# A change to a kernel

A Trainium2 kernel in raw Bass. Each change is traced through the code before it is run; then its result is given, and at the end why.

## The inputs

From the reference program:

~~~python
D_MODEL = 1024
BATCH = 1
SEQ = 128
DEPTH = 2
DEC_BATCH = 1
DEC_SEQ = 512
PAST_LEN = 128
GRID_W = 64
CHUNK = 128
D_MIX = D_MODEL
D_GMLP = D_MIX // 2
D_MLSTM = D_MIX - D_GMLP
H_GMLP = 4
H_MLSTM = 4
DH = D_MLSTM // H_MLSTM
CONV_K = 3
N_KEYS = 128
N_EXPERTS = N_KEYS * N_KEYS
PEER_HEADS = 8
PEER_TOPK = 16
D_KEY = 256
D_HALF = D_KEY // 2
N_GATES = 4 * H_MLSTM
D_IN = 2 * D_GMLP + 4 * D_MLSTM + N_GATES
SPLITS = [D_GMLP, 2 * D_GMLP, 2 * D_GMLP + 2 * D_MLSTM, 2 * D_GMLP + 3 * D_MLSTM, 2 * D_GMLP + 4 * D_MLSTM]
EPS = 1e-6
kernel_name = 'hybrid_gmlp_mlstm_peer_diffusion_step'
_drawn_inputs = setup_inputs
def setup_inputs(seed: int = 0) -> dict:
    key = jax.random.key(seed)
    ks = jax.random.split(key, 24)
    nrm = lambda k, shape, s: s * jax.random.normal(k, shape, jnp.float32)
    f_off = jnp.linspace(3.0, 6.0, H_MLSTM)
    z_off = jnp.zeros((H_MLSTM,), jnp.float32)
    gate_off = jnp.stack([z_off, f_off, z_off, f_off])
    return {
        'x_prompt': nrm(ks[0], (BATCH, SEQ, D_MODEL), 1.0),
        'x_sample': nrm(ks[1], (DEC_BATCH, DEC_SEQ, D_MODEL), 1.0),
        'state_C': nrm(ks[2], (DEC_BATCH, DEPTH, 2, H_MLSTM, DH, DH), DH ** -0.5),
        'state_n': nrm(ks[3], (DEC_BATCH, DEPTH, 2, H_MLSTM, DH), 1.0),
        'state_m': nrm(ks[4], (DEC_BATCH, DEPTH, 2, H_MLSTM), 0.5),
        'c': nrm(ks[5], (DEC_BATCH, D_MODEL), 1.0),
        'c_ctx': nrm(ks[6], (D_MODEL,), 1.0),
        'w_mod': nrm(ks[7], (DEPTH, D_MODEL, 6 * D_MODEL), 0.5 * D_MODEL ** -0.5),
        'b_mod': nrm(ks[8], (DEPTH, 6 * D_MODEL), 0.02),
        'w_in': nrm(ks[9], (DEPTH, D_MODEL, D_IN), D_MODEL ** -0.5),
        'b_gate': gate_off[None] + nrm(ks[10], (DEPTH, 4, H_MLSTM), 0.1),
        'conv_w': nrm(ks[11], (DEPTH, CONV_K, CONV_K, 2 * D_MLSTM), 0.3),
        'w_s': nrm(ks[12], (DEPTH, H_GMLP, CHUNK, CHUNK), CHUNK ** -0.5),
        'b_s': 1.0 + nrm(ks[13], (DEPTH, H_GMLP, CHUNK), 0.1),
        'mlstm_norm_w': 1.0 + nrm(ks[14], (DEPTH, D_MLSTM), 0.05),
        'w_out': nrm(ks[15], (DEPTH, D_MIX, D_MODEL), D_MIX ** -0.5),
        'peer_wq': nrm(ks[16], (DEPTH, D_MODEL, PEER_HEADS * D_KEY), D_MODEL ** -0.5),
        'peer_keys': nrm(ks[17], (DEPTH, PEER_HEADS, 2, N_KEYS, D_HALF), D_HALF ** -0.5),
        'peer_u': nrm(ks[18], (DEPTH, N_EXPERTS, D_MODEL), D_MODEL ** -0.5),
        'peer_v': nrm(ks[19], (DEPTH, N_EXPERTS, D_MODEL), 0.5),
        'final_norm_w': 1.0 + nrm(ks[20], (D_MODEL,), 0.05),
    }
def setup_inputs(seed=0):
    import zlib
    import numpy as np
    out = dict(_drawn_inputs(seed))
    spreads = {}
    factors = {'state_C': 4.438, 'state_n': 4.2, 'state_m': 6.365, 'mlstm_norm_w': 4.339}
    for name, (base, spread) in spreads.items():
        noise = np.random.default_rng([zlib.crc32(name.encode()), seed]).standard_normal(out[name].shape)
        drawn = base * np.exp(spread * noise) if base else spread * noise
        out[name] = __import__('jax').numpy.asarray(drawn.astype(out[name].dtype))
    for name, factor in factors.items():
        out[name] = (out[name] * factor).astype(out[name].dtype)
    return out
~~~

## The kernel

This version passes the check below. Parts that the changes do not touch are left out, as marked.

~~~python
from contextlib import ExitStack
import concourse.bass as bass
from concourse import mybir
F32 = mybir.dt.float32
U32 = mybir.dt.uint32
ALU = mybir.AluOpType
ACT = mybir.ActivationFunctionType
AX = mybir.AxisListType
P = 128
D = 1024
KD = D // P
SAMPLE_TILES = 4
TILES = SAMPLE_TILES + 1
CTX = TILES - 1
T = TILES * P
NS = SAMPLE_TILES * P
# ... lines 17 to 22 left out
D_G = 512
# ... lines 24 to 26 left out
PH = 8
TOPK = 16
EPS = 1e-6
LOWEST = -3.0e38
DENSE = 3
ND = DENSE * P
GATHERED = (3, 4)
# ... lines 34 to 39 left out
OCT = 8
KEPT = P // 2
GW = NX - KEPT
FIRST_AT, NEXT_AT = 0, 24
SLOTS = 80
HIDDEN = TOPK - P // SHARES
BUNITS = P // PARTS // TOPK
ROUNDS = (0, 1, 1 + BUNITS, 1 + BUNITS + PH, 1 + BUNITS + 2 * PH)
# ... lines 48 to 54 stand in the diff
def up_to(n, share):
    return sum(share[m % 4] for m in range(n))
BY_VECTOR = [2 + OCT - BY_SCALAR[m] - BY_POOL[m] for m in range(4)]
def gathered_done(j):
    begun = HIDDEN + BY_STEP * max(0, min(j, STEADY) - 1)
# ... lines 60 to 77 left out
    def do(self, ins, sem=None):
        sem = self.own if sem is None else sem
        ins.then_inc(sem, 1)
        self.sent[sem.name] = (sem, self.sent.get(sem.name, (sem, 0))[1] + 1)
        return ins
    def settle(self):
        for name, (sem, n) in self.sent.items():
            if self.settled.get(name) != n:
                self.eng.wait_ge(sem, n)
                self.settled[name] = n
def build(nc, io):
    ctx = ExitStack()
    cleared, made = [], {}
    def sb(name, shape, dt=F32):
        return ctx.enter_context(nc.sbuf_tensor(name, shape, dt))
    def sem(name):
        if name not in made:
            made[name] = ctx.enter_context(nc.semaphore(name))
            cleared.append(made[name])
        return made[name]
    with ctx:
        x_res = sb("x_res", [P, TILES, D])
        y_nat = sb("y_nat", [P, TILES, D])
        big = sb("big", [P, 32000])
        gates_area = sb("gates_area", [P, 4480])
# ... lines 103 to 138 left out
        def carve(area, at, *shape, dt=None):
            n = 1
            for s in shape:
                n *= s
            v = area[:, at:at + n]
            if dt is not None:
                v = v.bitcast(dt)
            if len(shape) == 2:
                return v.rearrange("p (a b) -> p a b", a=shape[0])
            if len(shape) == 3:
                return v.rearrange("p (a b c) -> p a b c", a=shape[0], b=shape[1])
            return v
        wm_buf = [carve(big, 13312, KD, D), carve(big, 21504, KD, D)]
        wst = carve(mixw.rearrange("p a b -> p (a b)"), 0, HEADS, P)
        normw = mixw[:, 1, :]
        mrow = carve(big, 29696, 2, D // 4)
        grow = carve(big, 30720, 2 * DEPTH, 2 * P)
        h_t = carve(big, 0, KD, T)
        wq = [carve(big, 5120, KD, D), carve(big, 5120 + 8192, KD, D)]
        w_qk, w_v, w_vs = wq[0], carve(big, 13312, KD, D_G), carve(big, 17408, KD, D_G)
        w_u, w_o = carve(big, 21504, KD, D_G), carve(big, 25600, KD, D_G)
        w_out = carve(big, 21504, KD, D)
        y_flat = y_nat.rearrange("p t d -> p (t d)")
        qk_t = carve(y_flat, 0, KD, T)
        p_w = carve(big, 5120, R, T)
        v_a = carve(big, 10240, TILES, HEADS, VA)
        vs = carve(big, 13312, TILES, D_G)
        ua = carve(big, 15872, TILES, D_G)
        og = carve(big, 18432, TILES, D_G)
        hm = big[:, 20992:21504]
        wv = [carve(big, 29696 + n * 2 * HEADS * VA, HEADS, 2 * VA) for n in range(2)]
        xn = [big[:, 29696 + n * D:29696 + (n + 1) * D] for n in range(2)]
        c_st = [carve(y_flat, 2560, HEADS, 2 * VA), carve(y_flat, 2560 + 2 * HEADS * VA, HEADS, 2 * VA),
                carve(big, 13312, HEADS, 2 * VA), carve(big, 13312 + 2 * HEADS * VA, HEADS, 2 * VA)]
# ... lines 173 to 175 left out
        gate1_b = carve(gates_area, 0, 2, D)
        yT = [carve(gates_area, 2048 + n * D, KD, P) for n in range(2)]
        junk = [kn_area[:, 2064 + n * P:2064 + (n + 1) * P] for n in range(3)] + [gates_area[:, 4096:4096 + P]]
        gate_b = carve(kn_area, 0, 2, D)
        keys_t = carve(kn_area, 0, 2 * PH, N_KEYS)
        def rows(i):
            return gates_area[0:ROWS, i * T:(i + 1) * T]
        g_a, g_lf, g_b, g_m, g_wp, g_em, g_nm = [rows(i) for i in range(7)]
        g_we = g_lf
        exp_idx = carve(gates_area, 0, TILES, P, dt=U32)
        exp_gate = carve(gates_area, T, TILES, P)
        exp_i1 = carve(gates_area, 2 * T, TILES, P)
        exp_i2 = carve(gates_area, 3 * T, TILES, P)
        NB_ = len(GATHERED)
        q_r, q_g = carve(big, 21504, 2, ND), carve(kn_area, 2048, 2, len(GATHERED) * P)
        cut_a = carve(big, 22272, 2, ND)
        top_va = carve(big, 23040, DENSE, 2 * PH, TOPK)
        top_ia = carve(big, 23808, DENSE, 2 * PH, TOPK, dt=U32)
        top_ifa = carve(big, 24576, DENSE, 2 * PH, TOPK)
        cand_a = carve(big, 25344, DENSE, PH, SLOTS)
        cut2_a = carve(big, 27264, DENSE, SLOTS)
# ... lines 197 to 203 stand in the diff
        choice_t = carve(gates_area, 4 * T, 2, 3 * P)
        sc_b = carve(big, 27648, 2, 2 * PH, P)
        sc_4 = h_t[:, :, ND:T]
        mix_flat, wgate_flat = mixw.rearrange("p a b -> p (a b)"), wgate.rearrange("p k g r -> p (k g r)")
        keys_4, pos_4 = carve(gates_area, 0, 1, 2 * PH, TOPK), carve(gates_area, 256, 1, P, dt=U32)
        row_4, col_4, rowf_4 = carve(gates_area, T, 1, P, dt=U32), carve(gates_area, T + P, 1, P, dt=U32), carve(gates_area, T + 2 * P, 1, P)
        top_4, colf_4 = carve(gates_area, 2 * T, 1, 2 * PH, TOPK), carve(gates_area, 2 * T + 256, 1, P)
        index_4, gate_x4 = carve(gates_area, 3 * T, 1, 2 * PH, TOPK, dt=U32), carve(gates_area, 3 * T + 256, 1, P)
        flat_4 = gates_area[:, T:T + P]
        cand_4, cut_4, cut2_4 = carve(mix_flat, 0, 1, PH, SLOTS), carve(mix_flat, 640, 2, P), carve(mix_flat, 896, 1, SLOTS)
        eq_4 = wgate_flat
        u_ring = carve(big, 5120, USLOTS, D)
        v_ring = carve(big, 21504, VSLOTS, D)
        acc = big[:, 29696:30720]
        s_cin = sem("condition_loaded")
        v_s = [big[:, 30720:31744], y_nat[:, 2, :]]
        u_s = [y_nat[:, n, :].rearrange("p (k e) -> p k e", e=P) for n in range(2)]
        gelu_s = [gates_area[:, 2560 + n * NX:2560 + (n + 1) * NX] for n in range(2)]
        h_s = [gates_area[:, 2560 + n * NX:2560 + (n + 1) * NX] for n in (2, 3)]
        g_s = [gates_area[:, 2560 + 4 * NX:2560 + 5 * NX], kn_area[:, 2048:2048 + NX]]
        part_idx = carve(gates_area, 2560 + 5 * NX, 1, P // PARTS, dt=U32)
        part_gate = carve(gates_area, 2560 + 5 * NX + P // PARTS, 1, P // PARTS)
        a_idx = gates_area[:, 2560 + 5 * NX + 2 * P // PARTS:2560 + 5 * NX + 2 * P // PARTS + XA].bitcast(U32)
        a_gate = gates_area[:, 2560 + 5 * NX + 2 * P // PARTS + XA:2560 + 5 * NX + 2 * P // PARTS + 2 * XA]
        y_turned = carve(big, 5120, KD, 2 * P)
# ... lines 229 to 251 left out
        for l in range(DEPTH):
# ... lines 253 to 262 left out
            s_w = [sem(f"w_{n}") for n in ("qk", "v", "vs", "u", "o", "out_a", "out_b", "q0", "q1")]
# ... lines 264 to 288 left out
            s_pe = sem("projections_copied")
# ... lines 290 to 337 left out
            NQK = 3 if first else 4
            U_DONE = (1, 2, 4, 6, 7)
            NPROJ = 4 * TILES
# ... lines 341 to 346 left out
            def mix_sync(sp):
                def mod_weights(j):
                    past = [i for i in range(j) if place[i] == place[j]]
                    for half in range(2):
                        if past:
                            sp.wait_ge(s_wm_used, 2 * past[-1] + half + 1)
                        ks = slice(4 * half, 4 * half + 4)
                        sp.dma_start(wm_buf[place[j]][:, ks, :], wmod[j // 6, j % 6][:, ks, :]).then_inc(s_wm[2 * place[j] + half], 16)
                if first:
                    mod_weights(0)
                    sp.dma_start(x_res[:, 0:SAMPLE_TILES, :], io["x_sample"].rearrange("a (t p) d -> p (a t) d", p=P)).then_inc(s_in, 16)
# ... lines 358 to 361 left out
                sp.dma_start(w_qk, win[:, :, 2 * D_G:4 * D_G]).then_inc(s_w[0], 16)
# ... lines 363 to 366 left out
                sp.dma_start(normw, of("mlstm_norm_w", "a n -> a n").broadcast_to([P, D_G])).then_inc(s_load, 16)
# ... lines 368 to 371 left out
                sp.dma_start(w_v, win[:, :, 4 * D_G:5 * D_G]).then_inc(s_w[1], 16)
                sp.dma_start(w_vs, win[:, :, D_G:2 * D_G]).then_inc(s_w[2], 16)
# ... lines 374 to 377 left out
                sp.dma_start(w_u, win[:, :, 0:D_G]).then_inc(s_w[3], 16)
                sp.dma_start(w_o, win[:, :, 5 * D_G:6 * D_G]).then_inc(s_w[4], 16)
# ... lines 380 to 384 left out
                sp.dma_start(gate1_b.rearrange("p c d -> p (c d)"),
                             gate_rows[2 * l:2 * l + 1].broadcast_to([P, 2 * D])).then_inc(s_grl, 16)
# ... lines 387 to 390 left out
                sp.dma_start(w_out[:, 0:KD // 2, :], io["w_out"][L].rearrange("a (k p) n -> p (a k) n", p=P)[:, 0:KD // 2, :]).then_inc(s_w[5], 16)
                sp.wait_ge(s_mix, HEADS)
                sp.dma_start(both(c_st[3])[:, :, 1, 0:DH], states[:, HEADS:R, :]).then_inc(s_cl, 16)
                sp.wait_ge(s_pp, NPROJ)
                sp.dma_start(w_out[:, KD // 2:KD, :], io["w_out"][L].rearrange("a (k p) n -> p (a k) n", p=P)[:, KD // 2:KD, :]).then_inc(s_w[6], 16)
# ... lines 396 to 403 left out
                sp.dma_start(wq[0], wpq[:, :, 0:D]).then_inc(s_w[7], 16)
                sp.wait_ge(s_yt, 2 * TILES)
                sp.dma_start(wq[1], wpq[:, :, D:2 * D]).then_inc(s_w[8], 16)
# ... lines 407 to 414 left out
            def mix_tensor(pe):
# ... lines 416 to 475 left out
                pe.wait_ge(s_w[0], 16)
# ... lines 477 to 492 left out
                def project(i, w):
                    t = i % TILES
                    if i == 0:
                        pe.wait_ge(s_conv, KD - 1 if first else 5)
                    if i >= 2:
                        pe.wait_ge(s_pe, i - 1)
                    if t == 0:
                        pe.wait_ge(s_w[1 + i // TILES], 16)
                    for k in range(KD):
                        last = pe.matmul(ps[:, i % 2, :], h_t[:, k, t * P:(t + 1) * P], w[:, k, :], start=(k == 0), stop=(k == KD - 1))
                    last.then_inc(s_pp, 1)
# ... lines 504 to 519 left out
                for r in range(R):
                    row = 32 * (r // HEADS) + r % HEADS
                    last = pe.matmul(ps[:, 7, r * TILES:(r + 1) * TILES], ident[0:ROWS, row:row + 1].broadcast_to([ROWS, P]),
# ... lines 523 to 535 left out
                for t in range(TILES):
                    project(TILES + t, w_vs)
# ... lines 538 to 545 left out
                for t in range(TILES):
                    project(2 * TILES + t, w_u)
# ... lines 548 to 552 left out
                for h in range(HEADS):
                    if h >= 2:
                        pe.wait_ge(s_ya, 2 * (h - 1))
                    for a, b in ((0, SAMPLE_TILES), (SAMPLE_TILES, TILES)):
# ... lines 557 to 559 left out
                def chunk_sum(n):
                    c = UO[n]
                    pe.wait_ge(s_wv, n + 1)
                    if n == 0:
                        pe.wait_ge(s_ke, TILES)
                        pe.wait_ge(s_ya, 2 * HEADS)
                    else:
                        pe.wait_ge(s_ue, U_DONE[n - 1])
                    a, b = {0: (0, VA), SAMPLE_TILES - 1: (VA, 2 * VA)}.get(c, (0, 2 * VA))
# ... lines 569 to 577 stand in the diff
                        pe.wait_ge(s_ue, U_DONE[4])
                        pe.wait_ge(s_cs, 1)
                    else:
                        pe.wait_ge(s_ua, n)
                    for i in range(2):
# ... lines 583 to 597 left out
                        if t >= 2:
                            pe.wait_ge(s_hb, 4 * (t - 1))
                    for h in range(HEADS):
                        last = pe.transpose(ps[:, 2 + part, h * P:(h + 1) * P], src[:, t, h * P:(h + 1) * P], ident[:, :])
                    last.then_inc(s_yt, 1)
# ... lines 603 to 615 stand in the diff
                for t in range(TILES):
                    mlstm(t, 0)
# ... lines 618 to 623 stand in the diff
                        out(t - 1, 1)
                    mixed(t, 0, ua)
                    mixed(t, 1, og)
                for half in range(2):
                    out(CTX, half)
# ... lines 629 to 634 left out
            def mix_scalar(act):
# ... lines 636 to 654 left out
                for t in range(TILES + 1 if first else 0):
# ... lines 656 to 658 left out
                    if t >= 1:
                        act.wait_ge(s_rv, t)
                        act.activation(y_nat[:, t - 1, :], x_res[:, t - 1, :], ACT.Identity, scale=stat[:, 1, t - 1:t]).then_inc(s_xn, 1)
# ... lines 662 to 674 left out
                def project(i):
                    phase, t = i // TILES, i % TILES
                    act.wait_ge(s_pp, i + 1)
                    src = ps[:, i % 2, :]
                    if phase == 0:
                        act.activation(v_a[:, t, :, 0:DH], src.rearrange("p (h d) -> p h d", d=DH), ACT.Copy).then_inc(s_pe, 1)
                    else:
                        act.activation((vs, ua, og)[phase - 1][:, t, :], src, ACT.Sigmoid if phase == 3 else ACT.Copy).then_inc(s_pe, 1)
                for n, j in enumerate(JO):
# ... lines 684 to 693 left out
                    if n == KD - 1:
                        project(0)
# ... lines 696 to 699 left out
                act.dma_start(p_w.rearrange("p r t -> p (r t)"),
                              minus_m[R * l:R * (l + 1), :].rearrange("(o r) t -> o (r t)", o=1).broadcast_to([P, R * T])).then_inc(s_nm, 16)
                if first:
                    mod_rows(10)
                project(1)
# ... lines 705 to 709 left out
                project(2)
                if first:
                    mod_rows(NB - 1)
                for t in range(3, TILES):
                    project(t)
                if first:
                    gate_row(2 * DEPTH - 1)
                for t in range(TILES):
                    project(TILES + t)
# ... lines 719 to 725 left out
                project(2 * TILES)
# ... lines 727 to 730 left out
                project(2 * TILES + 1)
                natural_k(2)
                natural_k(3)
                project(2 * TILES + 2)
                natural_k(4)
# ... lines 736 to 742 stand in the diff
                        continue
                    if c < SAMPLE_TILES - 1:
                        act.activation(c_st[c + 1][:, :, 0:VA], ps[:, 4:8, 0:VA], ACT.Copy).then_inc(s_ue, 1)
                    if c > 0:
# ... lines 747 to 769 left out
                for t in range(TILES):
                    if t != CTX:
                        prior(t, 0)
                        prior(t, 1)
                    if t >= 2:
                        act.wait_ge(s_n2, t - 1)
                        norm2_scale(act, t - 2, 2, range(4), s_ha)
                    act.wait_ge(s_m5, t + 1)
# ... lines 778 to 783 stand in the diff
                norm2_scale(act, TILES - 2, 2, range(4), s_ha)
                norm2_rows(CTX)
            def mix_pool(pool):
                if first:
                    lane = Lane(pool, s_const)
# ... lines 789 to 792 left out
                    lane.do(pool.memset(exp_base[:, :], -float(N_EXPERTS)))
# ... lines 794 to 808 left out
                for h in range(HEADS):
                    pool.wait_ge(s_silu, 2 * h + 2)
                    pool.tensor_scalar(qk_t[:, HEADS + h, :], qk_t[:, HEADS + h, :], float(DH) ** -0.5, None, ALU.mult).then_inc(s_kn, 1)
                for n in range(R):
# ... lines 813 to 815 left out
                    pool.tensor_tensor(v, v, cap[:, d:d + 1, :].broadcast_to([P, TILES, P]), ALU.add).then_inc(s_e2, 1)
                pool.wait_ge(s_pe, TILES)
# ... lines 818 to 821 left out
                for n, c in enumerate(UO):
                    if n >= 2:
                        pool.wait_ge(s_u, n - 1)
                    pool.tensor_tensor(both(wv[n % 2]), v_a[:, c, :, :].unsqueeze(2).broadcast_to([P, HEADS, 2, VA]),
                                       cols[:, 3, c, :].rearrange("p (d h) -> p h d", d=2).unsqueeze(3).broadcast_to([P, HEADS, 2, VA]),
                                       ALU.mult).then_inc(s_wv, 1)
                pool.wait_ge(s_load, 16 * 5)
                for t in range(TILES):
                    pool.wait_ge(s_pe, 3 * TILES + t + 1)
                    pool.tensor_tensor(og[:, t, :], og[:, t, :], normw, ALU.mult).then_inc(s_ow, 1)
            def mix_vector(dve):
# ... lines 833 to 877 left out
                def conv(n):
                    j = JO[n]
                    src, dst = pair(n % NQK), qk_t[:, j, :]
# ... lines 881 to 885 left out
                    for tap in range(9):
# ... lines 887 to 889 left out
                        r0, r1 = max(0, -di), rr - max(0, di)
# ... lines 891 to 900 left out
                    dve.engine_nop().then_inc(s_conv, 1)
# ... lines 902 to 954 left out
                dve.engine_nop().then_inc(s_rowx, 1)
# ... lines 956 to 969 left out
                dve.engine_nop().then_inc(s_cc, 1)
                for h in range(HEADS):
                    for d in range(2):
# ... lines 973 to 976 left out
                        dve.tensor_tensor(v, v, cols[:, 0, :, r:r + 1].broadcast_to([P, TILES, P]), ALU.add).then_inc(s_e1, 1)
                    dve.wait_ge(s_sc, h + 1)
                    for d in range(2):
                        r = d * HEADS + h
                        dve.wait_ge(s_e3, 2 * h + d + 1)
                        dve.tensor_tensor(p_w[:, r, :], pair(1)[:, 0:T], p_w[:, r, :], ALU.mult).then_inc(s_p, 1)
                v20 = vs.rearrange("p t (h d) -> p (t h) d", d=DH)
                k20 = og.rearrange("p t (h d) -> p (t h) d", d=DH)
                dve.wait_ge(s_pe, 2 * TILES)
# ... lines 986 to 994 left out
                dve.wait_ge(s_pe, 3 * TILES)
# ... lines 996 to 1024 left out
                dve.engine_nop().then_inc(s_cs, 1)
# ... lines 1026 to 1029 left out
                dve.engine_nop().then_inc(s_cs, 1)
# ... lines 1031 to 1053 left out
                def out(t, half):
                    cnd = 1 if t == CTX else 0
                    sl = slice(half * 512, (half + 1) * 512)
                    dve.wait_ge(s_o5, 2 * t + half + 1)
# ... lines 1058 to 1079 left out
                for t in range(TILES):
# ... lines 1081 to 1102 left out
                    dve.engine_nop().then_inc(s_yb, 1)
# ... lines 1104 to 1113 left out
            own6 = sem("peer_vector_steps")
            s_q = sem("queries")
            s_qe = sem("queries_copied")
            s_s = sem("key_scores")
            s_top = sem("dense_key_scores_read")
            s_sbe = sem("gathered_key_scores_copied")
            s_tv = sem("best_keys_taken")
            s_cd = sem("pairs_added")
# ... lines 1122 to 1127 stand in the diff
            s_am = sem("scaled_one_hots")
            s_oh2 = sem("pool_one_hots")
            s_f = sem("gates_formed")
            s_fe = sem("gates_evacuated")
            s_gst = [sem(f"gates_stored_{n}") for n in range(2)]
# ... lines 1133 to 1142 left out
            s_qs = sem("rows_then_choices_then_share_sums_stored")
# ... lines 1144 to 1147 left out
            NG = len(GATHERED)
            G0 = GATHERED[0]
            SKIPPED = X0 // OCT
            GROUPS = DENSE * (P // OCT) - SKIPPED
            UNIT = [(i, t, u - ROUNDS[i]) for i, t in enumerate((CTX, G0, CTX, G0)) for u in range(ROUNDS[i], ROUNDS[i + 1])]
# ... lines 1153 to 1159 left out
            with nc.Block() as block:
                @block.sync
                def _(sp):
# ... lines 1163 to 1165 left out
                    def store(i, half):
                        t0 = X0 if (i, half) == (0, 0) else 0
                        at = i * P + half * KEPT - X0
                        sp.dma_start(gate_dram[:, :, at + t0:at + KEPT].rearrange("j p t -> p j t"),
                                     gate_s[half][:, :, t0:KEPT]).then_inc(s_gst[half], 16)
# ... lines 1171 to 1178 left out
                    sp.wait_ge(s_nat, NG + 1)
                    sp.dma_start(part_rows[:, :], y_nat[0:X0, 0, :]).then_inc(s_qs, 16)
                    for n in range(NG):
                        sp.dma_start(late_rows[n], y_nat[:, GATHERED[n], :]).then_inc(s_qs, 16)
                    sp.wait_ge(s_qs, 16 * (1 + NG))
                    for t in range(XA):
                        sp.dma_start(y_nat[SHARES * t:SHARES * (t + 1), CTX, :],
                                     part_rows[XB + t:XB + t + 1, :].broadcast_to([SHARES, D])).then_inc(s_qr, 16)
                    for part in range(PARTS):
                        sp.dma_start(y_nat[XB * part:XB * (part + 1), G0, :], part_rows[0:XB, :]).then_inc(s_qr, 16)
                    sp.wait_ge(s_s, 4 * PH)
                    sp.dma_start(gate_b.rearrange("p c d -> p (c d)"),
                                 gate_rows[2 * l + 1:2 * l + 2].broadcast_to([P, 2 * D])).then_inc(s_grl, 16)
                    sp.wait_ge(s_sbe, 2 * PH)
                    sp.dma_start(ctx_scores.rearrange("p (g k) -> p g k", k=P), sc_b[:, 1, :, :]).then_inc(s_qs, 16)
# ... lines 1194 to 1197 left out
                    sp.dma_start(share_idx[:, :], exp_idx[XB:X0, 0, :]).then_inc(s_qs, 16)
                    sp.dma_start(share_gate[:, :], exp_gate[XB:X0, 0, :]).then_inc(s_qs, 16)
# ... lines 1200 to 1203 left out
                    sp.wait_ge(s_qs, 16 * (NG + 4))
                    sp.dma_start(a_idx, share_idx.rearrange("t (s r) -> (t s) r", r=XA)).then_inc(s_qd, 16)
                    sp.dma_start(a_gate, share_gate.rearrange("t (s r) -> (t s) r", r=XA)).then_inc(s_qd, 16)
                    for i in range(DENSE):
                        for half in range(2):
                            if (i, half) == (DENSE - 1, 1):
                                break
                            sp.wait_ge(s_fe, 16 * i + 8 * (half + 1) - SKIPPED)
                            store(i, half)
                    sp.wait_ge(s_gst[0], 16 * DENSE)
                    sp.wait_ge(s_gst[1], 16 * (DENSE - 1))
# ... lines 1215 to 1224 left out
                    else:
                        sp.dma_start(fw, io["final_norm_w"].broadcast_to([P, D])).then_inc(s_in, 16)
                        for n, t in enumerate(TAIL):
                            sp.wait_ge(s_xn, normed + n + 1)
                            dst = io["y_prompt"][0] if t == CTX else io["y_sample"][0, t * P:(t + 1) * P, :]
                            sp.dma_start(dst, y_nat[:, t, :]).then_inc(s_out, 16)
                        sp.wait_ge(s_out, 16 * TILES)
                @block.tensor
                def _(pe):
                    mix_tensor(pe)
                    def natural_rows(n):
                        pe.wait_ge(s_ha, 4 * SAMPLE_TILES + KD)
                        pe.wait_ge(s_hb, 4 * SAMPLE_TILES)
# ... lines 1238 to 1245 left out
                    pe.wait_ge(s_ha, 4 * DENSE)
                    pe.wait_ge(s_hb, 4 * DENSE)
                    for g in range(2 * PH + 1):
                        if g < 2 * PH:
                            if g % PH == 0:
                                pe.wait_ge(s_w[7 + g // PH], 16)
# ... lines 1252 to 1256 left out
                            last.then_inc(s_q, 1)
                        if g >= 1:
                            f = g - 1
                            if f == 0:
                                pe.wait_ge(s_key, 16)
                                pe.wait_ge(s_ha, 4 * SAMPLE_TILES)
                                pe.wait_ge(s_hb, 4 * SAMPLE_TILES)
# ... lines 1264 to 1274 left out
                    def choices(i):
                        if i == 0:
                            pe.wait_ge(s_top, PH)
                            pe.wait_ge(s_rk, 1)
                        else:
                            pe.wait_ge(s_sbe, 2 * PH)
                        for q, src in enumerate((exp_i1, exp_i2, exp_gate)):
                            last = pe.transpose(ps[:, CHOICE_BANK[i], q * P:(q + 1) * P], src[:, i, :], ident[:, :])
                        last.then_inc(s_ft, 1)
                    pe.wait_ge(s_nat, NG + 1)
                    for g in range(2 * PH + 1):
                        if g == CHOICE_AT:
                            choices(0)
                        if g < 2 * PH:
# ... lines 1289 to 1292 left out
                            last.then_inc(s_q, 1)
# ... lines 1294 to 1336 left out
                    pe.wait_ge(s_fe, GROUPS)
# ... lines 1338 to 1359 left out
                def _(act):
                    mix_scalar(act)
                    for g in range(2 * PH):
                        act.wait_ge(s_q, g + 1)
# ... lines 1364 to 1369 left out
                        if g in (4, 6):
                            act.wait_ge(s_back, g // 2 - 1)
                            act.activation(y_nat[:, GATHERED[g // 2 - 2], :], pair(3), ACT.Copy).then_inc(s_nat, 1)
                        if g == 8:
                            act.wait_ge(s_back, NG + 1)
                            act.activation(y_nat[0:X0, 0, :], pair(3)[0:X0, :], ACT.Copy).then_inc(s_nat, 1)
                    def choices(i):
                        act.wait_ge(s_ft, i + 1)
                        act.activation(choice_t[:, i % 2, :], ps[:, CHOICE_BANK[i], 0:3 * P], ACT.Copy).then_inc(s_ce, 1)
                    def scale_hots(n):
                        i, g = (n + SKIPPED) // 16, (n + SKIPPED) % 16
                        act.wait_ge(s_oh, up_to(n, BY_VECTOR) + 1)
                        for tt in range(BY_SCALAR[n % 4]):
                            t = 2 * P + OCT * g + tt
                            act.activation(hot1[:, n % HOTS, tt, :], hot1[:, n % HOTS, tt, :], ACT.Identity,
                                           scale=choice_t[:, i % 2, t:t + 1]).then_inc(s_am, 1)
                    def evacuate(n):
                        i, g = (n + SKIPPED) // 16, (n + SKIPPED) % 16
                        if i:
                            act.wait_ge(s_gst[g // 8], 16 * i)
                        act.wait_ge(s_f, n + 1)
# ... lines 1391 to 1396 stand in the diff
                            act.activation(q_g[:, g % 2, :], ps[:, g % 2, 0:NG * P], ACT.Copy).then_inc(s_qe, 1)
                        if g >= 1:
                            act.wait_ge(s_s, 2 * PH + g)
                            act.activation(sc_b[:, :, g - 1, :], ps[:, 6 + (g - 1) % 2, 0:NG * P].rearrange("p (t k) -> p t k", k=P), ACT.Copy).then_inc(s_sbe, 1)
# ... lines 1401 to 1417 stand in the diff
                        evacuate(n - 1)
                    evacuate(GROUPS - 1)
                    act.wait_ge(s_fe, GROUPS)
                    def kept(j, par):
# ... lines 1422 to 1429 left out
                    for j in range(N_KEYS):
# ... lines 1431 to 1441 left out
                        for q in range(gathered_done(j), gathered_done(j + 1)):
# ... lines 1443 to 1450 left out
                            for n in range(2):
                                if (kind, u, k) == ("dot", ROUNDS[n + 1] + 1, 6):
                                    act.wait_ge(s_fm, n + 1)
                                    act.dma_start(part_sums[n], y_nat[:, UNIT[ROUNDS[n]][1], :]).then_inc(s_qs, 16)
                                if (kind, u, k) == ("dot", ROUNDS[n + 1] + 1, 13):
                                    act.wait_ge(s_qs, 16 * (NG + 5 + n))
                                    act.wait_ge(s_qr, 16 * (XA + PARTS + n))
                                    act.dma_start(y_nat[:, UNIT[ROUNDS[n]][1], :], late_rows[n]).then_inc(s_qr, 16)
# ... lines 1459 to 1462 left out
                    def norm_rows(n):
                        t = TAIL[n]
                        act.wait_ge(s_rv, normed + n + 1)
                        act.activation(y_nat[:, t, :], x_res[:, t, :], ACT.Identity, scale=stat[:, 1, t:t + 1]).then_inc(s_xn, 1)
# ... lines 1467 to 1478 left out
                def _(dve):
# ... lines 1480 to 1536 left out
                    def shift(t0, t1, gate_x):
                        v = by_head(exp_gate[:, t0:t1, :])
                        lane.do(dve.tensor_tensor(by_head(gate_x), v, v[:, :, 0:1].broadcast_to([P, (t1 - t0) * PH, TOPK]), ALU.subtract), s_b7)
                    def softmax(t0, t1, count):
# ... lines 1541 to 1543 left out
                        lane.do(dve.tensor_reduce(sm, v, AX.X, ALU.add))
# ... lines 1545 to 1547 left out
                        lane.do(dve.tensor_tensor(v, v, sm.unsqueeze(2).broadcast_to([P, (t1 - t0) * PH, TOPK]), ALU.mult))
                        lane.settle()
                    def expert_rows(tile, flat):
                        lane.do(dve.scalar_tensor_tensor(out=flat, in0=exp_i1[:, tile, :], scalar=float(N_KEYS), in1=exp_i2[:, tile, :],
# ... lines 1552 to 1554 left out
                    lane.do(dve.tensor_scalar(exp_base[:, :], exp_base[:, :], float(N_EXPERTS), None, ALU.add))
# ... lines 1556 to 1561 left out
                    lane.do(dve.tensor_reduce(fold_a[:, XB:X0], ident.rearrange("p (t s) -> p t s", s=SHARES), AX.X, ALU.add))
                    for h in range(PH):
                        src = lambda x, t: ps[:, 2 + (2 * h + x) % 4, t * P:(t + 1) * P]
                        dst = lambda x, t: cut_a[:, x, t * P:(t + 1) * P]
                        dve.wait_ge(s_s, 2 * h + 2)
                        first_max(h, top_va, src)
                        cut_first(h, top_va, src, dst)
                        first_index(h, top_va, top_ia, src)
                        lane.settle()
                        dve.engine_nop().then_inc(s_top, 1)
                        second_max(h, top_va, dst)
                        dve.engine_nop().then_inc(s_tv, 1)
                        second_index(h, top_va, top_ia, dst)
                        if h:
                            best_pairs(h - 1, h, 0, cand_a, cut2_a, pos_a)
                    best_pairs(PH - 1, PH, 0, cand_a, cut2_a, pos_a)
                    lane.settle()
# ... lines 1579 to 1603 stand in the diff
                        n = (h1 - h0) * TOPK
                        for a in range(TOPK):
                            lane.do(dve.scalar_tensor_tensor(
                                out=eq[:, 0:n * TOPK].rearrange("p (h k a) -> p h k a", k=TOPK, a=TOPK)[:, :, :, a],
                                in0=rank[:, 0, h0 * TOPK:h1 * TOPK].rearrange("p (h k) -> p h k", k=TOPK), scalar=float(a),
                                in1=v[:, h0:h1, x, a:a + 1].broadcast_to([P, h1 - h0, TOPK]), op0=ALU.is_equal, op1=ALU.mult))
                        lane.settle()
                        lane.do(dve.tensor_reduce(dst[:, h0 * TOPK:h1 * TOPK], eq[:, 0:n * TOPK].rearrange("p (s a) -> p s a", a=TOPK),
                                                  AX.X, ALU.add))
                        lane.settle()
                    def first_half(h, top, index, src, dst):
                        first_max(h, top, src)
                        cut_first(h, top, src, dst)
                        first_index(h, top, index, src)
                    def second_half(h, top, index, dst):
                        second_max(h, top, dst)
                        dve.engine_nop().then_inc(s_tv, 1)
                        second_index(h, top, index, dst)
                    src_4 = lambda h: (lambda x, t: sc_4[:, h, x * P:(x + 1) * P])
                    dst_4 = lambda x, t: cut_4[:, x, :]
                    for n in range(GROUPS):
# ... lines 1625 to 1627 left out
                        if n >= HOTS:
                            dve.wait_ge(s_f, n + 1 - HOTS)
                        some = BY_SCALAR[n % 4]
                        dve.tensor_tensor(hot1[:, n % HOTS, 0:some, :], iota_k[:, :].unsqueeze(1).broadcast_to([P, some, N_KEYS]),
                                          choice_t[:, i % 2, OCT * g:OCT * g + some].unsqueeze(2).broadcast_to([P, some, N_KEYS]),
                                          ALU.is_equal).then_inc(s_oh, 1)
                        dve.tensor_tensor(hot2[:, n % HOTS, :, :], iota_k[:, :].unsqueeze(1).broadcast_to([P, OCT, N_KEYS]),
                                          choice_t[:, i % 2, P + OCT * g:P + OCT * (g + 1)].unsqueeze(2).broadcast_to([P, OCT, N_KEYS]),
                                          ALU.is_equal).then_inc(s_oh, 1)
                        for tt in range(some, OCT - BY_POOL[n % 4]):
                            t = OCT * g + tt
                            dve.tensor_scalar(hot1[:, n % HOTS, tt, :], iota_k[:, :], choice_t[:, i % 2, t:t + 1],
                                              choice_t[:, i % 2, 2 * P + t:2 * P + t + 1], ALU.is_equal, ALU.mult).then_inc(s_oh, 1)
# ... lines 1641 to 1647 left out
                    dve.wait_ge(s_f, GROUPS)
# ... lines 1649 to 1685 left out
                    def resolve_keys(part, tile):
                        rank, x, dst = ((rowf_4, 0, exp_i1), (colf_4, 1, exp_i2))[part // 2]
# ... lines 1688 to 1780 left out
                    dve.tensor_tensor(y_turned[:, 4:8, X0:2 * P].rearrange("p (b n) t -> p b n t", n=2),
                                      ps[:, 2:4, 0:2 * MOVED].rearrange("p b (n t) -> p b n t", t=MOVED),
                                      mod[:, 44:48, 0:1].rearrange("p (b n) c -> p b n c", n=2).broadcast_to([P, 2, 2, MOVED]),
                                      ALU.mult).then_inc(s_yc, 1)
                    for n in range(NG):
                        root(n)
                    mean_square(2, y_nat[:, 2, :])
                    for n, t in ((3, 1), (4, 0)):
                        dve.wait_ge(s_fin, n)
                        lane.do(dve.tensor_tensor(x_res[:, t, :], x_res[:, t, :], pair(0 if t else 3), ALU.add))
                        mean_square(t, y_nat[:, t, :])
# ... lines 1792 to 1795 left out
                def _(pool):
                    mix_pool(pool)
                    def pairs(h, top, cand):
                        n = cand.shape[1]
                        one, two = top[:, :, 2 * h, :], top[:, :, 2 * h + 1, :]
                        pool.tensor_tensor(cand[:, :, h, 0:16], one[:, :, 0:1].broadcast_to([P, n, 16]), two, ALU.add).then_inc(s_cd, 1)
                        pool.tensor_tensor(cand[:, :, h, 16:72].rearrange("p t (a b) -> p t a b", b=8),
                                           one[:, :, 1:8].unsqueeze(3).broadcast_to([P, n, 7, 8]),
                                           two[:, :, 0:8].unsqueeze(2).broadcast_to([P, n, 7, 8]), ALU.add).then_inc(s_cd, 1)
                        pool.tensor_tensor(cand[:, :, h, 72:80], one[:, :, 8:16], two[:, :, 0:1].broadcast_to([P, n, 8]), ALU.add).then_inc(s_cd, 1)
# ... lines 1806 to 1811 stand in the diff
                            pool.wait_ge(s_ce, i + 1)
                        if n >= HOTS:
                            pool.wait_ge(s_f, n + 1 - HOTS)
                        for tt in range(OCT - BY_POOL[n % 4], OCT):
                            t = OCT * g + tt
                            pool.tensor_scalar(hot1[:, n % HOTS, tt, :], iota_k[:, :], choice_t[:, i % 2, t:t + 1],
                                               choice_t[:, i % 2, 2 * P + t:2 * P + t + 1], ALU.is_equal, ALU.mult).then_inc(s_oh2, 1)
# ... lines 1819 to 1842 left out
                    pool.wait_ge(s_gst[0], 16 * DENSE)
# ... lines 1844 to 1846 left out
                    pool.wait_ge(s_f, GROUPS)
                    for q in range(HIDDEN, 2 * TOPK * UNITS):
                        kind, u, k = gathered_op(q)
                        n = rows_before(u, k)
                        for half in range(2):
                            for at, past, top, cand in ((FIRST_AT + 3 + 3 * half, PH, top_4, cand_4), (NEXT_AT + 9 + 8 * half, 2 * PH, top_4, cand_4)):
                                if q == gathered_done(at):
                                    for h in range(4 * half, 4 * half + 4):
# ... lines 1855 to 1885 left out
def kernel(**inputs):
# ... lines 1887 to 1922 left out
    io = {k: nc.dram_tensor(f"in_{k}", v.shape, mybir.dt.from_np(v.dtype), kind="ExternalInput").ap() for k, v in arrays.items()}
    io.update({k: nc.dram_tensor(f"out_{k}", s, F32, kind="ExternalOutput").ap() for k, s in outs.items()})
# ... lines 1925 to 1929 left out
~~~

## The check

Each version is built for the chip and then run in the instruction-level simulator with its race detector on. The run must end, and the outputs must be finite and agree with the reference within bounds. A version can fail by a data race, a semaphore race, a deadlock, NaN or inf, wrong values, a read of memory that it has not written, or a refusal by the build. The simulator fills memory that was never written with NaN and refuses most reads of bytes that still belong to an earlier tile.

## Change 1, to the kernel above

~~~diff
--- before.py
+++ after.py
@@ -48,7 +48,9 @@
 UNITS = ROUNDS[-1]
 STEADY, BY_STEP = 18, 4
 HOTS = 3
-CHOICE_AT, CHOICE_BANK = 13, (4, 6, 7)
+RANKS_V = 11
+CHOICE_AT, CHOICE_BANK = 14, (4, 6, 7)
+PREBUILT = 2 * PH + 1 - CHOICE_AT
 BY_SCALAR = (4, 5, 4, 5)
 BY_POOL = (2, 2, 2, 1)
 HEAVY = (30, 32, 34, 36)
@@ -197,7 +199,10 @@
         gate_xa = carve(big, 23040, DENSE, P)
         pos_a, row_a, col_a = [carve(gates_area, 4 * T + n * ND, DENSE, P, dt=U32) for n in range(3)]
         rowf_a, colf_a = [carve(gates_area, 4 * T + n * ND, DENSE, P) for n in (3, 4)]
-        eq_a, key_tail = y_nat[:, 0:3, :], carve(gates_area, 4 * T, DENSE, P)
+        ranks_v, ranks_p = DENSE * P * RANKS_V, DENSE * P * (TOPK - RANKS_V)
+        eq_v, eq_p = carve(big, 21504, ranks_v), [y_nat[:, 0:3, :].rearrange("p t d -> p (t d)")[:, 0:ranks_p], carve(big, 21504 + ranks_v, ranks_p)]
+        keys_by_head = lambda x: top_ifa.rearrange("p t (h x) a -> p (t h) x a", x=2)[:, :, x, :]
+        key_tail = carve(gates_area, 4 * T, DENSE, P)
         gate_s = [carve(big, 5120 + n * N_KEYS * KEPT, N_KEYS, KEPT) for n in range(2)]
         hot1 = carve(big, 21504, HOTS, OCT, P)
         hot2 = carve(big, 21504 + HOTS * OCT * P, HOTS, OCT, P)
@@ -569,9 +574,10 @@
                     for h in range(HEADS):
                         last = pe.matmul(ps[:, 4 + h, a:b], k_n[:, c, h * DH:(h + 1) * DH], wv[n % 2][:, h, a:b], start=True, stop=True)
                     last.then_inc(s_u, 1)
-                for t in range(TILES):
+                for t in range(SAMPLE_TILES):
                     project(3 * TILES + t, w_o)
-                    chunk_sum(t)
+                    for n in {0: (0,), 1: (1, 2), 2: (3,), 3: (4,)}[t]:
+                        chunk_sum(n)
                 def mlstm(t, x):
                     n = 2 * t + x
                     if n == 0:
@@ -603,13 +609,14 @@
                 def out(t, half):
                     n = 2 * t + half
                     if n < 2:
-                        pe.wait_ge(s_pe, NPROJ)
+                        pe.wait_ge(s_pe, NPROJ - 1 + n)
                         pe.wait_ge(s_w[5], 16)
-                        pe.wait_ge(s_w[6], 16)
                     else:
                         pe.wait_ge(s_t5, n - 1)
                     pe.wait_ge(s_ye, 2 * t + 2)
                     for k in range(KD):
+                        if n == 0 and k == KD // 2:
+                            pe.wait_ge(s_w[6], 16)
                         last = pe.matmul(ps[:, half, :], yT[t % 2][:, k, :], w_out[:, k, half * 512:(half + 1) * 512],
                                          start=(k == 0), stop=(k == KD - 1))
                     last.then_inc(s_o5, 1)
@@ -618,6 +625,8 @@
                     if t >= 1:
                         out(t - 1, 0)
                     mlstm(t, 1)
+                    if t == 0:
+                        project(4 * TILES - 1, w_o)
                     if t >= 2:
                         norm2_transposes(pe, t - 2, 2)
                     if t >= 1:
@@ -736,7 +745,8 @@
                 project(2 * TILES + 3)
                 project(2 * TILES + 4)
                 for n, c in enumerate(UO):
-                    project(3 * TILES + n)
+                    if n != 2:
+                        project(3 * TILES + max(0, n - (n > 2)))
                     act.wait_ge(s_u, n + 1)
                     if c == CTX:
                         act.activation(c_ctx, ps[:, 4:8, 0:2 * VA], ACT.Copy).then_inc(s_ue, 1)
@@ -778,6 +788,8 @@
                     act.activation(ss5[:, 4 * t:4 * t + 4], ss5[:, 4 * t:4 * t + 4], ACT.Sqrt).then_inc(s_r5, 1)
                     mixed(t, 0)
                     mixed(t, 1)
+                    if t == 0:
+                        project(4 * TILES - 1)
                     if t >= 1:
                         norm2_rows(t - 1)
                 act.wait_ge(s_n2, TILES - 1)
@@ -1122,6 +1134,9 @@
             s_b7 = sem("pair_scores_shifted")
             s_e7 = sem("pair_exponentials")
             s_rk = sem("choices_ready")
+            s_rd = sem("dense_ranks_known")
+            s_eq = sem("ranks_compared_by_gpsimd")
+            s_kp = sem("keys_by_gpsimd")
             s_ft = sem("choices_transposed")
             s_ce = sem("choices_copied")
             s_oh = sem("vector_one_hots")
@@ -1391,6 +1406,8 @@
                         act.activation(gate_s[g // 8][:, :, OCT * (g % 8):OCT * (g % 8 + 1)], pair(1 + n % 2).rearrange("p (t j) -> p j t", j=P),
                                        ACT.Copy).then_inc(s_fe, 1)
                     for g in range(2 * PH + 1):
+                        if g == CHOICE_AT:
+                            choices(0)
                         if g < 2 * PH:
                             act.wait_ge(s_q, 2 * PH + g + 1)
                             act.wait_ge(s_s, 2 * PH + g - 1)
@@ -1401,17 +1418,14 @@
                         if g == 5:
                             act.wait_ge(s_b7, 1)
                             act.activation(exp_gate[:, 0:DENSE, :], gate_xa, ACT.Exp).then_inc(s_e7, 1)
-                        if g == CHOICE_AT:
-                            choices(0)
-                        if g >= 2 * PH + 1 - HOTS:
-                            scale_hots(g - (2 * PH + 1 - HOTS))
-                    for n in range(HOTS, GROUPS):
+                        if g >= CHOICE_AT:
+                            scale_hots(g - CHOICE_AT)
+                    for n in range(PREBUILT - 1):
+                        evacuate(n)
+                    for n in range(PREBUILT, GROUPS):
                         i, g = (n + SKIPPED) // 16, (n + SKIPPED) % 16
                         if g == 10 and i + 1 < DENSE:
                             choices(i + 1)
-                        if n == HOTS:
-                            evacuate(0)
-                            evacuate(1)
                         scale_hots(n)
                         if n == HOTS + 3:
                             act.activation(sc_4, sc_b[:, 0, :, :].rearrange("p (k a) b -> p k (a b)", a=2), ACT.Copy).then_inc(s_sbe, 1)
@@ -1579,25 +1593,27 @@
                     shift(0, DENSE, gate_xa)
                     lane.do(dve.tensor_copy(top_ifa.rearrange("p a b c -> p (a b c)"), top_ia.rearrange("p a b c -> p (a b c)")))
                     ranks_of_slots(pos_a, row_a, col_a, rowf_a, colf_a)
-                    dve.wait_ge(s_qs, 16 * (1 + NG))
-                    def dense_keys(x, rank, dst):
-                        eq = eq_a.rearrange("p t d -> p (t d)").rearrange("p (s k a) -> p s k a", k=TOPK, a=TOPK // 2)
-                        key = top_ifa.rearrange("p t (h x) a -> p (t h) x a", x=2)
-                        for half in range(2):
-                            for a in range(TOPK // 2):
-                                r = half * TOPK // 2 + a
-                                lane.do(dve.scalar_tensor_tensor(
-                                    out=eq[:, :, :, a], in0=rank.rearrange("p t (h k) -> p (t h) k", k=TOPK), scalar=float(r),
-                                    in1=key[:, :, x, r:r + 1].broadcast_to([P, DENSE * PH, TOPK]), op0=ALU.is_equal, op1=ALU.mult))
-                            lane.settle()
-                            lane.do(dve.tensor_reduce((dst, key_tail)[half].rearrange("p t s -> p (t s)"),
-                                                      eq.rearrange("p s k a -> p (s k) a"), AX.X, ALU.add))
-                            lane.settle()
-                        lane.do(dve.tensor_tensor(dst, dst, key_tail, ALU.add))
-                    dense_keys(0, rowf_a, exp_i1[:, 0:DENSE, :])
+                    dve.engine_nop().then_inc(s_rd, 1)
+                    def dense_ranks(x, rank):
+                        eq, key = eq_v.rearrange("p (s k a) -> p s k a", k=TOPK, a=RANKS_V), keys_by_head(x)
+                        for a in range(RANKS_V):
+                            lane.do(dve.scalar_tensor_tensor(
+                                out=eq[:, :, :, a], in0=rank.rearrange("p t (h k) -> p (t h) k", k=TOPK), scalar=float(a),
+                                in1=key[:, :, a:a + 1].broadcast_to([P, DENSE * PH, TOPK]), op0=ALU.is_equal, op1=ALU.mult))
+                        lane.settle()
+                    def key_sum(eq, ranks, dst):
+                        lane.do(dve.tensor_reduce(dst.rearrange("p t s -> p (t s)"), eq.rearrange("p (s a) -> p s a", a=ranks), AX.X, ALU.add))
+                        lane.settle()
+                    dense_ids = exp_i1[:, 0:DENSE, :], exp_i2[:, 0:DENSE, :]
+                    for x, rank in enumerate((rowf_a, colf_a)):
+                        dense_ranks(x, rank)
+                        key_sum(eq_v, RANKS_V, dense_ids[x])
                     softmax(0, DENSE, 1)
-                    dense_keys(1, colf_a, exp_i2[:, 0:DENSE, :])
-                    lane.settle()
+                    for x in range(2):
+                        dve.wait_ge(s_kp, x + 1)
+                        key_sum(eq_p[x], TOPK - RANKS_V, key_tail)
+                        lane.do(dve.tensor_tensor(dense_ids[x], dense_ids[x], key_tail, ALU.add))
+                        lane.settle()
                     expert_rows(0, colf_a[:, 0, :])
                     def keys_of_slots(rank, x, keys, eq, dst, h0, h1):
                         v = keys.rearrange("p t (h x) a -> p (t h) x a", x=2)
@@ -1806,6 +1822,16 @@
                     for h in range(PH):
                         pool.wait_ge(s_tv, h + 1)
                         pairs(h, top_va, cand_a)
+                    pool.wait_ge(s_rd, 1)
+                    pool.wait_ge(s_qs, 16 * (1 + NG))
+                    for x, rank in enumerate((rowf_a, colf_a)):
+                        shape = [P, DENSE * PH, TOPK, TOPK - RANKS_V]
+                        v = eq_p[x].rearrange("p (s k a) -> p s k a", k=TOPK, a=TOPK - RANKS_V)
+                        for a in range(RANKS_V, TOPK):
+                            pool.tensor_scalar(v[:, :, :, a - RANKS_V], rank.rearrange("p t (h k) -> p (t h) k", k=TOPK), float(a), 1.0,
+                                               ALU.is_equal, ALU.mult).then_inc(s_eq, 1)
+                        pool.wait_ge(s_eq, (TOPK - RANKS_V) * (x + 1))
+                        pool.tensor_tensor(v, v, keys_by_head(x)[:, :, RANKS_V:TOPK].unsqueeze(2).broadcast_to(shape), ALU.mult).then_inc(s_kp, 1)
                     for n in range(GROUPS):
                         i, g = (n + SKIPPED) // 16, (n + SKIPPED) % 16
                         if n == 0 or g == 0:
~~~

### Trace

1. Hunks in order.
- Constants: RANKS_V = 11, CHOICE_AT 13→14, PREBUILT = 17−14 = 3.
- Buffers: eq_a (y_nat) is replaced by eq_v in `big` at 21504, and eq_p[0] in y_nat, eq_p[1] in `big` after eq_v; keys_by_head is a view of top_ifa.
- PE: w_o projections interleave with chunk sums; project(19) moves behind mlstm(0,1).
- PE out: s_pe and s_w[6] waits are loosened.
- ACT: matching project order, with project(19) after mixed(0,1).
- New semaphores s_rd, s_eq, s_kp.
- ACT: choices(0) moves to the top of g=14; scale_hots and evacuate are reordered.
- DVE: dense_keys is replaced by dense_ranks, key_sum and a delayed sum of GPSIMD's share; the s_qs wait is removed.
- GPSIMD: rank compares and products are added.

2. Projection order. PE runs project 15, chunk 0; 16, chunks 1 and 2; 17, chunk 3; 18, chunk 4. ACT: n=0 gives 15, n=1 gives 16, n=2 none, n=3 gives 15+max(0,2)=17, n=4 gives 18. Both orders match. Chunk 2 needs only s_wv and the earlier s_ue, which ACT gives after s_u 2 without another projection. No cycle appears here.

3. project(19): `pe.wait_ge(s_pe, i - 1)` asks 18, so project 17, the last user of bank 1, is copied out. ACT copies 19 after mixed(0,1), whose transposes PE issues after project 19. Those transposes may need `og` tile 0, which GPSIMD scales at s_pe 16, already reached. GPSIMD waits for s_pe 20 only for tile 4. The cycle suspected here does not form. Hidden parts of the DVE code cannot be checked for a wait on 20.

4. out(0,0) uses bank 0: NPROJ−1+0 = 19 covers project 18. out(0,1) uses bank 1: 20 covers project 19. The second half of w_out lands at 25600..29696 over w_o, gated by `sp.wait_ge(s_pp, NPROJ)`, so PE has read w_o. PE waits for s_w[6] before k=4 of n=0, and every later k≥4 follows on PE. Both banks and weights are covered.

5. Choices. PE transposes at its g=14, after queuing its g=13 body; ACT asks s_ft at g=14 after finishing g=13. ACT scales units 0, 1, 2 at g=14, 15, 16, evacuates 0 and 1, then n=3 starts the loop with `evacuate(n - 1)` = 2. No unit is lost or doubled. DVE builds its first HOTS=3 units without s_f, so scaling is fed.

6. GPSIMD work. Its operands are SBUF. v is [P,24,16,5], and the key view merges t and h at step 32 (256 = 8·32), so three free dims suffice. s_eq reaches 5, then 10; the wait 5(x+1) matches and orders the cores before the product. s_kp reaches 1, then 2. It waits for s_qs 16·3 = 48, the stores from y_nat, before overwriting tiles 0 and 1 with 1920 words. The removed DVE wait has moved to the engine that now writes y_nat. That closes for eq_p[0].

7. Space of eq_v. ranks_v = 3·128·11 = 4224, so eq_v is big[21504:25728]. eq_p[1] is 1920 words, 25728..27648, ending where sc_b begins. Which names live in the first range during dense_ranks? cut_a 22272..23040 and top_va 23040..23808 are finished on DVE. gate_xa is 23040..23424 (384 words). top_ifa is 24576..25344 (3·16·16 = 768 words). The last two need tracing.

8. gate_xa. DVE writes it in `shift(0, DENSE, gate_xa)`, incrementing s_b7. ACT at g=5 does `act.wait_ge(s_b7, 1)` and reads `gate_xa` for the Exp, then increments s_e7. After the shift, DVE does the copy, the ranks, s_rd, then dense_ranks, which writes eq[:, :, :, 0] at 21504+11j. For j=140 that is 23044, inside gate_xa. Is there a printed wait on s_e7 first? The only candidate is in `softmax(0, DENSE, 1)`, after both dense_ranks calls; its wait line is left out. lane.settle waits for DVE's own increments only. ACT must also get through gathered queries up to g=5, so nothing makes its read earlier. In the old code the comparison scratch was y_nat, so this conflict is new.

9. top_ifa. Does any gating separate GPSIMD's reads of keys 11..15 from DVE's writes? GPSIMD starts after s_rd, which DVE raises before dense_ranks. Then DVE writes 21504+11j+a while GPSIMD reads `keys_by_head(x)[:, :, RANKS_V:TOPK]` at 24576+32s+16x+11 onward. For a=0, j=280 gives 24584, inside top_ifa; over a=0..10 every word of 24576..25344 is written. DVE has no wait between s_rd and these writes except its own; s_kp is waited for only after softmax. This is a cross-engine write against a read of the same SBUF bytes, with no order at all.

10. Values as well: DVE itself reads `in1=key[:, :, a:a + 1]` from top_ifa after earlier instructions have put products there. For example, a=0 overwrites 24584, key 8 of tile 0, head 0, x=0, with a masked product. Rank 8 then takes a wrong key, and the x=1 pass finds almost nothing of the original keys. Wrong expert ids follow, perhaps even before any timing matters.

11. Remaining: the eq_v overlap with q_r (21504) is harmless, because DVE has waited s_s for all dense scores, whose matmuls follow the query reads. Hot1 and hot2 reuse this area after key_sum on DVE; GPSIMD's hots wait for s_ce, after choices. Neither adds a fault.

12. Weighing. No deadlock shows in the projection or choice reordering. The scratch eq_v lies over live gate_xa and top_ifa. Wrong values are certain too, but they are seen only at the outputs; the unordered accesses by ACT (gate_xa) and GPSIMD (top_ifa) against DVE's writes occur in the first layer, and the race detector is on. The forecast is a data race in `big` at dense_ranks, with wrong values behind it.

Verdict before the run: it fails with a data race (chance of passing: 3 in 100).

### Result

The version failed with a data race.

~~~text
RaceCondition: Single-core race (core 0)
READ(big) without proper synchronization with prior op WRITE(big) which is DVE instruction #856, but this READ is only synchronized with DVE instructions through #854.
Prior Instruction I-5540 : DVE TensorScalarPtr out=[dt.float32@big_set+21504:[[32000, 128], [11, 384]]] in=[dt.float32@gates_area_set+3712:[[4480, 128], [1, 384]], 0, dt.float32@big_set+24576:[[32000, 128], [32, 24], [0, 16]]] op0=AluOpType.is_equal reverse0=False op1=AluOpType.mult reverse1=False apply_transpose=False is_tensor_scalar_addr=False is_scalar_tensor_tensor=True is_tensor_tensor_scan=False negate_second_output=False  update:S[peer_vector_steps]++1
Current Instruction I-5541 : DVE TensorScalarPtr out=[dt.float32@big_set+21505:[[32000, 128], [11, 384]]] in=[dt.float32@gates_area_set+3712:[[4480, 128], [1, 384]], 1, dt.float32@big_set+24577:[[32000, 128], [32, 24], [0, 16]]] op0=AluOpType.is_equal reverse0=False op1=AluOpType.mult reverse1=False apply_transpose=False is_tensor_scalar_addr=False is_scalar_tensor_tensor=True is_tensor_tensor_scan=False negate_second_output=False  update:S[peer_vector_steps]++1
~~~

## Trying a fix

Step 10 found it: write I-5540 steps by 11 from big+21504 through `top_ifa`, and I-5541 reads keys from big+24577. Steps 8 and 9 name the same slip towards ACT and GPSIMD. `gate_xa` and `top_ifa` need space outside `eq_v`; `y_nat` has exactly 1152 words left after `eq_p[0]`.

~~~diff
--- before.py
+++ after.py
@@ -194,8 +194,8 @@
         top_va = carve(big, 23040, DENSE, 2 * PH, TOPK)
         top_ia = carve(big, 23808, DENSE, 2 * PH, TOPK, dt=U32)
-        top_ifa = carve(big, 24576, DENSE, 2 * PH, TOPK)
+        top_ifa = carve(y_flat, DENSE * P * (TOPK - RANKS_V), DENSE, 2 * PH, TOPK)
         cand_a = carve(big, 25344, DENSE, PH, SLOTS)
         cut2_a = carve(big, 27264, DENSE, SLOTS)
-        gate_xa = carve(big, 23040, DENSE, P)
+        gate_xa = carve(y_flat, DENSE * P * (TOPK - RANKS_V + 2), DENSE, P)
         pos_a, row_a, col_a = [carve(gates_area, 4 * T + n * ND, DENSE, P, dt=U32) for n in range(3)]
         rowf_a, colf_a = [carve(gates_area, 4 * T + n * ND, DENSE, P) for n in (3, 4)]
~~~

`top_ifa` takes 1920..2688 and `gate_xa` 2688..3072 of `y_nat`, beside `eq_p[0]`, so no scratch write reaches them. Both now precede any wait for `s_qs`, but the stores read tiles 0, 3 and 4 only, and the `s_s` waits put earlier PE reads of tiles 1 and 2 behind. The risks are a left-out user of those tiles and the reordered projections. Chance of passing: 82 in 100.

The patched version passed the check.

The run confirms that with `top_ifa` and `gate_xa` out of `big` the version passes; it was not run on a chip. That cures the fault by space alone: no wait is added, and neither the split with GPSIMD nor the projection order is given up. Separate runs did not test the two moves. "`y_nat` has exactly 1152 words left" holds only for tiles 0 to 2, from which `eq_p[0]` is cut; tiles 3 and 4 lie beyond them.

## Why change 1 failed

The rule: scratch must not cover an operand that the loop filling it still reads. The fault comes from the two carves: a write of rank 0 and a read of rank 1 meet at word 24705 (j=291, s=4), and `lane.settle()` comes only after all eleven ranks. Before the change `eq_a` lay in `y_nat`, away from the keys. A chip would be harmed (not run): the x=0 pass overwrites every key word even in perfect order. The Trainium skill's Vector engine page adds that the drain does not make a same-engine read-after-write safe.

The trace in hindsight. Steps 7, 9 and 10 decided it. Step 10 saw DVE reading keys after its own products but booked this as wrong values; with no settle between ranks it is also the reported race. Step 12 put the race on ACT and GPSIMD against DVE, where the check named DVE against DVE.

Those two other overlaps follow from printed lines, but no run shows them. Step 8 called `softmax` the only candidate for a wait on `s_e7`, which the printed lines do not support: for `gate_xa` a wait could also sit in the left-out body of `ranks_of_slots`; for `top_ifa` it could not help, since `s_rd` is raised after that call and the printed `dense_ranks` waits for nothing from GPSIMD. The patched version has neither, because both buffers lie outside `eq_v`.

Step 3 rested partly on left-out DVE lines. The patched version keeps that projection order and passes, which settles the doubt for the simulator.

To carry over. When a scratch buffer is moved or enlarged inside a shared arena, list every live name in its word range, including the operands of the very loop that fills it, and check overlaps between any two instructions of one engine with no settle between them.
